# A change to a kernel

A Trainium2 kernel in Tile. Each change is traced through the code before it is run; then its result is given, and at the end why.

## The inputs

From the reference program:

~~~python
D_MODEL = 1024
BATCH = 1
SEQ = 1024
DEPTH = 2
PLE_DIM = 256
EPS = 1e-6
MLA_HEADS = 4
MLA_Q_RANK = 384
MLA_KV_RANK = 256
MLA_NOPE = 128
MLA_ROPE = 64
MLA_V = 128
MLA_WIDTH = MLA_HEADS * MLA_V
ROPE_THETA = 10000.0
Q_BLOCK = 128
GLA_HEADS = 4
GLA_DK = 64
GLA_DV = 128
GLA_WIDTH = GLA_HEADS * GLA_DV
GLA_GATE_RANK = 16
GLA_TAU = 16.0
GLA_CHUNK = 64
D_MIX = MLA_WIDTH + GLA_WIDTH
IN_SPLITS = (
    MLA_Q_RANK,
    MLA_KV_RANK,
    MLA_ROPE,
    MLA_WIDTH,
    GLA_HEADS * GLA_DK,
    GLA_HEADS * GLA_DK,
    GLA_WIDTH,
    GLA_GATE_RANK,
    GLA_GATE_RANK,
    GLA_WIDTH,
)
D_IN = sum(IN_SPLITS)
kernel_name = "hymba_mla_gla_bidir_encoder"
_drawn_inputs = setup_inputs
def setup_inputs(seed: int = 0) -> dict:
    key = jax.random.key(seed)
    ks = jax.random.split(key, 24)
    nrm = lambda k, shape, fan_in: jax.random.normal(k, shape, jnp.float32) * fan_in ** -0.5
    gain = lambda k, shape: 1.0 + 0.02 * jax.random.normal(k, shape, jnp.float32)
    L = DEPTH
    x = jax.random.normal(ks[0], (BATCH, SEQ, D_MODEL), jnp.float32)
    p = jax.random.normal(ks[1], (DEPTH, BATCH, SEQ, PLE_DIM), jnp.float32)
    offs = jax.random.randint(ks[2], (BATCH, 1), 0, 1024, dtype=jnp.int32)
    positions = offs + jnp.arange(SEQ, dtype=jnp.int32)[None, :]
    return {
        "x": x,
        "p": p,
        "positions": positions,
        "ln_mix": gain(ks[3], (L, D_MODEL)),
        "w_in": nrm(ks[4], (L, D_MODEL, D_IN), D_MODEL),
        "mla_q_norm": gain(ks[5], (L, MLA_Q_RANK)),
        "w_uq": nrm(ks[6], (L, MLA_Q_RANK, MLA_HEADS * (MLA_NOPE + MLA_ROPE)), MLA_Q_RANK),
        "mla_kv_norm": gain(ks[7], (L, MLA_KV_RANK)),
        "w_ukv": nrm(ks[8], (L, MLA_KV_RANK, MLA_HEADS * (MLA_NOPE + MLA_V)), MLA_KV_RANK),
        "gla_w_gate_fwd": nrm(ks[9], (L, GLA_GATE_RANK, GLA_HEADS * GLA_DK), GLA_GATE_RANK),
        "gla_b_gate_fwd": 0.1 * jax.random.normal(ks[10], (L, GLA_HEADS * GLA_DK), jnp.float32),
        "gla_w_gate_bwd": nrm(ks[11], (L, GLA_GATE_RANK, GLA_HEADS * GLA_DK), GLA_GATE_RANK),
        "gla_b_gate_bwd": 0.1 * jax.random.normal(ks[12], (L, GLA_HEADS * GLA_DK), jnp.float32),
        "gla_out_norm": gain(ks[13], (L, GLA_DV)),
        "w_out": nrm(ks[14], (L, D_MIX, D_MODEL), D_MIX),
        "ple_norm": gain(ks[15], (L, D_MODEL)),
        "w_ple_gate": nrm(ks[16], (L, D_MODEL, D_MODEL), D_MODEL),
        "w_ple_proj": nrm(ks[17], (L, PLE_DIM, D_MODEL), PLE_DIM),
        "final_norm": gain(ks[18], (D_MODEL,)),
    }
def setup_inputs(seed=0):
    import zlib
    import numpy as np
    out = dict(_drawn_inputs(seed))
    spreads = {}
    factors = {'ln_mix': 2.869,
     'mla_q_norm': 8.0,
     'mla_kv_norm': 8.0,
     'gla_b_gate_fwd': 3.733,
     'gla_b_gate_bwd': 3.884,
     'gla_out_norm': 5.47,
     'ple_norm': 195.749,
     'final_norm': 24.372}
    for name, (base, spread) in spreads.items():
        noise = np.random.default_rng([zlib.crc32(name.encode()), seed]).standard_normal(out[name].shape)
        drawn = base * np.exp(spread * noise) if base else spread * noise
        out[name] = __import__('jax').numpy.asarray(drawn.astype(out[name].dtype))
    for name, factor in factors.items():
        out[name] = (out[name] * factor).astype(out[name].dtype)
    return out
~~~

## The kernel

This version passes the check below.

~~~python
from contextlib import ExitStack
import numpy as np
import concourse.bass as bass
import concourse.tile as tile
from concourse import mybir
from concourse._compat import with_exitstack
from concourse.masks import make_identity
F32 = mybir.dt.float32
F32R = mybir.dt.float32r
I32 = mybir.dt.int32
U32 = mybir.dt.uint32
AF = mybir.ActivationFunctionType
ALU = mybir.AluOpType
AX = mybir.AxisListType
PSUM = bass.MemoryType.PSUM
P = 128
S = 1024
D = 1024
DEPTH = 2
HC = 512
EPS = 1e-6
NH = 4
CH = 64
NCH = S // CH
TAU = 16.0
SCALE = 192.0 ** -0.5
T_SMALL, T_GQ, T_GK, T_GV, T_CKV, T_CQ, T_GG, T_GA = 0, 1, 3, 5, 9, 11, 14, 18
N_IN = 22
TAIL = (slice(0, 736), slice(736, 1024))
KEEP = (4, 5, 6, 7)
V_LN, V_QN, V_KVN, V_ON, V_PN, V_BG, V_LAYER = 0, 8, 11, 13, 14, 22, 26
V_FIN = DEPTH * V_LAYER
V_INV = V_FIN + 8
NV = V_INV + 1
BUFS = (41, 3, 2, 5)
WTAG = "aux"
ORDER = ("K0 R0 Q0 G0+ Z0 V0 K1 S0 Z1 V1 O0 S1 Q1 D0 Z2 G1 G2 P0 O1 S2 C0 Z3 D1 C1 N0 D2 O2 S3 G3 M0 A0 O3 X0 A1 E0 A2 A3+ H0 k0 T0 s0 v0 H2 k1+ s1 k2 b0 H1 k3 s2 y1 b1 H3+ s3 b2 v1 s4 y0 y3 b3 y2 s5 b4 w0 w1+ s6 w2 b5 w3+ s7 w4 b6 w5+ s8 w6 w7 b7",
         "Q0 K0 Z0 V0 S0 Z1 V1 S1 Q1 K1 Z2 G0 O0 S2 G1 Z3 G2+ C0 O1 D0 O2 S3 G3 C1 N0 D1 D2+ O3 M0 X0 A0 A1 E0 A2 k0 y2 H0 A3 T0 s0 v0 H3 k1+ s1 H1 b0 H2 s2 k2 b1 s3 y0 k3+ b2 v1 s4 y3 y1 b3 s5 b4 w0 w1+ s6 w2+ b5 w3 s7 w4 b6 w5+ s8 w6+ w7 b7")
ENG = dict(at="V", qi="V", qb="P", og="P", gate="P", sq="V", kT="A", put="A", o="A", ple="A", hadd="V")
TCKW = {"schedule_with_timeline_sim": True}
@with_exitstack
def hybrid_encoder(ctx: ExitStack, tc: tile.TileContext, xT, pT, pos, vecs, w_in, wq, wk, wv,
                   wz, w_out, w_gate, w_proj, outT, dbg=None):
    nc = tc.nc
    dbg = dbg or {}
    cp = ctx.enter_context(tc.tile_pool(name="const", bufs=1))
    wp = ctx.enter_context(tc.tile_pool(name="wp", bufs=2))
    rp = ctx.enter_context(tc.tile_pool(name="rp", bufs=BUFS[0]))
    sp = ctx.enter_context(tc.tile_pool(name="sp", bufs=BUFS[1]))
    pp = ctx.enter_context(tc.tile_pool(name="pp", bufs=2, space=PSUM))
    def dram(shape, name):
        return tc.dram_tile(shape, F32, name=name)
    ident = cp.tile([P, P], F32, name="ident")
    make_identity(nc, ident)
    ones = cp.tile([P, 1], F32, name="ones")
    nc.vector.memset(ones, 1.0)
    ones_r = cp.tile([P, P], F32R, name="ones_r")
    nc.vector.memset(ones_r.bitcast(F32), 1.0)
    mask = cp.tile([P, 2, CH], F32, name="mask")
    wide = cp.tile([P, P], F32, name="wide")
    for d, sgn in ((0, 1), (1, -1)):
        nc.vector.memset(wide, 1.0)
        nc.gpsimd.affine_select(out=wide, in_=wide, pattern=[[sgn, P]], compare_op=ALU.is_ge,
                                fill=0.0, base=0, channel_multiplier=-sgn)
        for half in (slice(0, CH), slice(CH, P)):
            nc.vector.tensor_copy(mask[half, d], wide[half, half])
    rmask = cp.tile([P, S], mybir.dt.bfloat16, name="rmask")
    nc.gpsimd.memset(rmask, 1.0)
    nc.gpsimd.memset(rmask.rearrange("p (n c) -> p n c", c=CH)[:, :, 0:1], 0.0)
    vec = cp.tile([P, NV], F32, name="vec")
    def bank2(tag="mm"):
        return pp.tile([P, 2, HC], F32, tag=tag, name="ps")
    def on(site):
        return {"P": nc.gpsimd, "V": nc.vector}[ENG[site]]
    def copy(site, dst, src):
        if ENG[site] == "A":
            nc.scalar.activation(dst, src, AF.Copy)
        else:
            nc.vector.tensor_copy(dst, src)
    other = [False]
    first = [True]
    def pick(tag):
        return {"mm": "aux", "aux": "mm"}[tag] if other[0] else tag
    def flat(t):
        return t.rearrange("p a b -> p (a b)")
    def st(shape=(P, S), dt=F32, name="st"):
        return sp.tile(list(shape), dt, tag="st", name=name)
    def mt(dt=F32, name="mt"):
        return rp.tile([P, S], dt, tag="r", name=name)
    def dump(name, ap):
        if name in dbg:
            nc.sync.dma_start(dbg[name], ap)
    def split(hi, lo, src, scale=None):
        if scale is not None:
            nc.scalar.activation(hi, src, AF.Copy, scale=scale)
            nc.vector.scalar_tensor_tensor(lo, src, scale, hi.bitcast(F32), op0=ALU.mult, op1=ALU.subtract)
            return
        nc.scalar.activation(hi, src, AF.Copy)
        nc.vector.tensor_tensor(lo, src, hi.bitcast(F32), op=ALU.subtract)
    def split_gain(hi, lo, src, g):
        nc.scalar.activation(hi, src, AF.Copy, scale=g)
        nc.vector.scalar_tensor_tensor(lo, src, g, hi.bitcast(F32), op0=ALU.mult, op1=ALU.subtract)
    def load_split(src, n, dst=None):
        raw = wp.tile([P, HC], F32, tag="wr", name="wr", bufs=BUFS[2])
        hi, lo = dst or (wp.tile([P, HC], F32R, tag=t, name=t, bufs=BUFS[3]) for t in ("wh", "wl"))
        with tc.high_priority():
            nc.sync.dma_start(raw[:, :n], src)
        nc.scalar.activation(hi[:, :n], raw[:, :n], AF.Copy)
        if first[0]:
            nc.gpsimd.tensor_tensor(lo[:, :n], raw[:, :n], hi[:, :n].bitcast(F32), op=ALU.subtract)
        else:
            nc.scalar.activation(lo[:, :n], raw[:, :n], AF.Copy, scale=-1.0)
            nc.gpsimd.dma_start(lo[:, :n], src, accum_op=ALU.add)
        return hi, lo
    def load_w8(src, keep=False):
        ops = []
        if keep:
            whole = mt(F32R, "kwh"), mt(F32R, "kwl")
        for half in range(2):
            c = slice(half * HC, (half + 1) * HC)
            hi, lo = load_split(src[:, c], HC, [t[:, c] for t in whole] if keep else None)
            ops += [(hi[:, k * P:(k + 1) * P], lo[:, k * P:(k + 1) * P]) for k in range(4)]
        return ops
    def mm3(ps, ws, xs):
        n = len(ws)
        for i, ((wh, wl), (xh, xl)) in enumerate(zip(ws, xs)):
            for j, (a, b) in enumerate(((wh, xh), (wl, xh), (wh, xl))):
                for c in range(2):
                    nc.tensor.matmul(ps[:, c, :], lhsT=a, rhs=b[:, c * HC:(c + 1) * HC],
                                     start=(i == 0 and j == 0), stop=(i == n - 1 and j == 2))
    def rstd(acc, width, n=S, tmp=st, res=mt, col=None):
        if isinstance(acc, tuple):
            mat, parts = ones_r.bitcast(F32), acc
        else:
            mat, parts = ones_r, (tmp(dt=F32R, name="sqh"), tmp(dt=F32R, name="sql"))
            split(parts[0][:, :n], parts[1][:, :n], acc)
        ps = flat(bank2("aux"))
        for c in range(0, n, HC):
            w = slice(c, min(c + HC, n))
            for i, part in enumerate(parts):
                nc.tensor.matmul(ps[:, w], lhsT=mat, rhs=part[:, w], start=(i == 0), stop=(i == len(parts) - 1))
        r = res(name="rstd")
        nb = n // 32
        nc.vector.transpose(r[:, :n], ps[:, :n])
        a = cp.tile([P, 32], F32, tag="nwa", name="nwa", bufs=2)[:, :nb]
        y = cp.tile([P, 32], F32, tag="nwy", name="nwy", bufs=2)[:, :nb]
        t = cp.tile([P, 32], F32, tag="nwt", name="nwt", bufs=2)[:, :nb]
        nc.vector.tensor_scalar(a, r[:, :n].rearrange("p (b i) -> p b i", i=32)[:, :, 0], 0.5 / width, 0.5 * EPS,
                                op0=ALU.mult, op1=ALU.add)
        nc.vector.tensor_scalar(y.bitcast(I32), a.bitcast(I32), 1, None, op0=ALU.arith_shift_right)
        nc.vector.tensor_scalar(y.bitcast(I32), y.bitcast(I32), -1.0, float(0x5F3759DF - 2 ** 22 - 2 ** 31),
                                op0=ALU.mult, op1=ALU.add)
        for _ in range(3):
            nc.vector.tensor_tensor(t, y, y, op=ALU.mult)
            nc.vector.tensor_tensor(t, t, a, op=ALU.mult)
            nc.vector.scalar_tensor_tensor(y, t, -1.5, y, op0=ALU.add, op1=ALU.mult)
        if col is not None:
            for g in range(4):
                nc.vector.tensor_copy(col[g * 32:(g + 1) * 32], y.rearrange("p (b g) -> p g b", g=4)[g * 32:(g + 1) * 32, g])
        nc.vector.transpose(r[:, :n], y.unsqueeze(2).to_broadcast((P, nb, 32)))
        return r
    class SquareSum:
        def __init__(self):
            self.acc = None
        def add(self, t, eng=None):
            if self.acc is None:
                self.acc = mt(name="acc")
                nc.scalar.activation(self.acc, t, AF.Square)
            else:
                q = st(name="sq")
                nc.scalar.activation(q, t, AF.Square)
                (eng or on("sq")).tensor_tensor(self.acc, self.acc, q, op=ALU.add)
    projd = [dram([8, P, S], f"projd{i}") for i in range(DEPTH)]
    h1d = dram([8, P, S], "h1d")
    cosd = dram([32, S], "cosd")
    sind = dram([32, S], "sind")
    def ple_projection(i):
        ops = []
        for k in range(2):
            raw = st(name="praw")
            hi, lo = mt(F32R, name="ph"), mt(F32R, name="pl")
            n = HC if (i, k) == (0, 0) else S
            for c in range(0, S, n):
                with ExitStack() as first:
                    if n == HC:
                        first.enter_context(tc.high_priority())
                    nc.sync.dma_start(raw[:, c:c + n], pT[i, k][:, c:c + n])
                split(hi[:, c:c + n], lo[:, c:c + n], raw[:, c:c + n])
            ops.append((hi, lo))
        for g in range(4):
            hi, lo = load_split(w_proj[i, g], HC)
            for c in range(2):
                ps = bank2()
                mm3(ps, [(hi[:, (k * 2 + c) * P:(k * 2 + c + 1) * P],
                          lo[:, (k * 2 + c) * P:(k * 2 + c + 1) * P]) for k in range(2)], ops)
                o = st(name="po")
                copy("ple", o, flat(ps))
                nc.sync.dma_start(projd[i][g * 2 + c], o)
    def rotary_tables():
        n = S // 4
        work = mt(name="rot")
        kk, ang, *rs = (work[:, i * n:(i + 1) * n] for i in range(4))
        posi = kk.bitcast(I32)
        for b in range(4):
            nc.sync.dma_start(posi[b * 32:(b + 1) * 32], pos[:, b * n:(b + 1) * n].to_broadcast((32, n)))
        nc.vector.tensor_copy(ang, posi)
        nc.vector.tensor_scalar(ang, ang, vec[:, V_INV:V_INV + 1], None, op0=ALU.mult)
        MAGIC = 12582912.0
        TWO_PI = 2.0 * np.pi
        C1 = 6.28125
        C2 = float(np.float32(np.round((TWO_PI - C1) * 2 ** 20) / 2 ** 20))
        C3 = float(np.float32(TWO_PI - C1 - C2))
        for r, dst, quarter in zip(rs, (sind, cosd), (0.0, 0.25)):
            nc.vector.tensor_scalar(kk, ang, 1.0 / TWO_PI, quarter, op0=ALU.mult, op1=ALU.add)
            nc.vector.tensor_scalar(kk, kk, MAGIC, None, op0=ALU.add)
            nc.vector.tensor_scalar(kk, kk, -MAGIC, None, op0=ALU.add)
            nc.vector.scalar_tensor_tensor(r, kk, -C1, ang, op0=ALU.mult, op1=ALU.add)
            nc.vector.scalar_tensor_tensor(r, kk, -C2, r, op0=ALU.mult, op1=ALU.add)
            nc.vector.scalar_tensor_tensor(r, kk, -C3, r, op0=ALU.mult, op1=ALU.add)
            if quarter:
                nc.vector.tensor_scalar(r, r, float(np.pi / 2), None, op0=ALU.add)
            nc.vector.tensor_scalar(r, r, 3.1415925, -3.1415925, op0=ALU.min, op1=ALU.max)
            nc.scalar.activation(r, r, AF.Sin)
            for b in range(4):
                nc.sync.dma_start(dst[:, b * n:(b + 1) * n], r[b * 32:(b + 1) * 32])
    ple_projection(0)
    nc.sync.dma_start(vec, vecs)
    xs = []
    sq = SquareSum()
    for k in range(8):
        raw = mt(name="xraw")
        nc.sync.dma_start(raw, xT[k])
        hi, lo = mt(F32R, "x0h"), mt(F32R, "x0l")
        split_gain(hi, lo, raw, vec[:, V_LN + k:V_LN + k + 1])
        sq.add(raw, nc.gpsimd if k % 2 else nc.vector)
        xs.append((hi, lo))
    for L in range(DEPTH):
        vb = L * V_LAYER
        def gv(off, j):
            return vec[:, vb + off + j:vb + off + j + 1]
        gad = dram([4, P, S], f"gad{L}")
        ygd = dram([4, P, S], f"ygd{L}")
        rc = cp.tile([P, 8], F32, tag="rc", name="rc", bufs=2)
        r_x = rstd(sq.acc, D, col=rc)
        afb = mt(name="afb").rearrange("p (d t c) -> p d t c", d=2, c=CH)
        nc.gpsimd.memset(afb, 0.0)
        wzr = st(name="wzr")[0:32, 0:HC]
        wzt = mt(F32R, name="wzt")[:, 0:HC]
        nc.sync.dma_start(wzr, wz[L])
        nc.scalar.activation(wzt[0:32], wzr, AF.Copy)
        nc.scalar.activation(wzt[32:64], wzr, AF.Copy)
        nc.vector.tensor_tensor(wzt[64:96], wzr, wzt[0:32].bitcast(F32), op=ALU.subtract)
        def in_tile(t, tag="mm"):
            ps = bank2(pick(tag))
            mm3(ps, load_w8(w_in[L, t]), xs)
            return ps
        def in_small():
            ps = in_tile(T_SMALL)
            o = mt(name="small")
            nc.vector.tensor_tensor(o[0:32], flat(ps)[0:32], r_x[0:32], op=ALU.mult)
            lr = mt(F32R, name="lr")
            nc.scalar.activation(lr[0:32], o[0:32], AF.Copy)
            nc.vector.tensor_tensor(lr[32:64], o[0:32], lr[0:32].bitcast(F32), op=ALU.subtract)
            nc.scalar.activation(lr[64:96], o[0:32], AF.Copy)
            nc.vector.tensor_tensor(o[64:128], flat(ps)[64:128], r_x[64:128], op=ALU.mult)
            return o, lr
        def in_qk(t, j, scale, tag="mm"):
            ps = flat(in_tile(t + j, tag))
            pair = (mt(name="gqk0"), mt(name="gqk1"))
            for o, own, other in ((pair[0], slice(0, CH), slice(CH, P)), (pair[1], slice(CH, P), slice(0, CH))):
                nc.vector.scalar_tensor_tensor(o[own], ps[own], scale, r_x[own], op0=ALU.mult, op1=ALU.mult)
                nc.sync.dma_start(o[other], o[own])
            return pair
        def in_v(pair):
            ps = [flat(bank2(tag)).rearrange("p (t c) -> p t c", c=2 * P) for tag in ("mm", "aux")]
            for b in range(4):
                src = w_in[L, T_GV + 2 * pair + b // 2]
                hi, lo = load_split(src[:, (b % 2) * HC:(b % 2 + 1) * HC], HC)
                for k in (2 * b, 2 * b + 1):
                    c = slice((k % 2) * 2 * P, (k % 2 + 1) * 2 * P)
                    for t in range(8):
                        tok = slice(t * P, (t + 1) * P)
                        for n, (x_, w_) in enumerate(((xs[k][0], hi), (xs[k][0], lo), (xs[k][1], hi))):
                            nc.tensor.matmul(ps[t // 4][:, t % 4, :], lhsT=x_[:, tok], rhs=w_[:, c],
                                             start=(k == 0 and n == 0 and t % 2 == 0),
                                             stop=(k == 7 and n == 2 and t % 2 == 1))
            res = []
            for half in range(2):
                v = mt(name="gv").rearrange("p (t c) -> p t c", c=2 * P)
                nc.vector.tensor_tensor(v, ps[half], rc[:, half * 4:half * 4 + 4].unsqueeze(2).to_broadcast((P, 4, 2 * P)),
                                        op=ALU.mult)
                res.append(v)
            return [[res[t // 4][:, t % 4, h * P:(h + 1) * P] for t in range(8)] for h in range(2)]
        def in_gate(t, j, tile=st):
            ps = in_tile(t + j)
            o = tile(name="gate")
            nc.vector.tensor_tensor(o, flat(ps), r_x, op=ALU.mult)
            nc.scalar.activation(o, o, AF.Silu)
            return o
        def in_ga(j):
            nc.sync.dma_start(gad[j], in_gate(T_GA, j))
        def gla_decay(h, q2, k2):
            ps = bank2("aux")
            for c in range(2):
                nc.tensor.matmul(ps[:, c, :], lhsT=wzt[0:96, h * P:(h + 1) * P], rhs=lr[0:96, c * HC:(c + 1) * HC],
                                 start=True, stop=True)
            z, a = mt(name="z"), mt(name="a")
            bg = gv(V_BG, h)
            nc.scalar.activation(z, flat(ps), AF.Identity, bias=bg)
            nc.scalar.activation(a, flat(ps), AF.Abs, bias=bg)
            nc.scalar.activation(a, a, AF.Exp, scale=-1.0)
            nc.scalar.activation(a, a, AF.Ln, bias=1.0)
            nc.vector.scalar_tensor_tensor(z, z, 0.0, a, op0=ALU.min, op1=ALU.subtract)
            b = mt(name="b")
            nc.vector.tensor_tensor_scan(b[0:CH], rmask[0:CH], z[0:CH], 0.0, op0=ALU.mult, op1=ALU.add)
            nc.vector.tensor_tensor_scan(b[CH:P, ::-1], rmask[CH:P], z[CH:P, ::-1], 0.0, op0=ALU.mult, op1=ALU.add)
            b3 = b.rearrange("p (n c) -> p n c", c=CH)
            ref = cp.tile([P, NCH], F32, tag="ref", name="ref", bufs=2)
            last = cp.tile([P, NCH], F32, tag="last", name="last", bufs=2)
            for rows, ri, li in ((slice(0, CH), CH // 2 - 1, CH - 1), (slice(CH, P), CH // 2, 0)):
                nc.vector.tensor_copy(ref[rows], b3[rows, :, ri])
                nc.vector.tensor_copy(last[rows], b3[rows, :, li])
            d = mt(name="d")
            nc.vector.tensor_tensor(d.rearrange("p (n c) -> p n c", c=CH), b3,
                                    ref.unsqueeze(2).to_broadcast((P, NCH, CH)), op=ALU.subtract)
            nc.vector.tensor_tensor(ref, last, ref, op=ALU.subtract)
            nc.scalar.activation(ref, ref, AF.Exp, scale=1.0 / TAU)
            nc.scalar.activation(last, last, AF.Exp, scale=1.0 / TAU)
            beta, alpha = ref, last
            qi = mt(name="qi")
            nc.scalar.activation(qi, d, AF.Exp, scale=1.0 / TAU)
            nc.scalar.activation(d, d, AF.Exp, scale=-1.0 / TAU)
            nc.scalar.activation(b, b, AF.Exp, scale=1.0 / TAU)
            nc.vector.tensor_tensor(d, d, k2, op=ALU.mult)
            nc.vector.tensor_tensor(k2.rearrange("p (n c) -> p n c", c=CH), d.rearrange("p (n c) -> p n c", c=CH),
                                    beta.unsqueeze(2).to_broadcast((P, NCH, CH)), op=ALU.mult)
            on("qi").tensor_tensor(qi, qi, q2, op=ALU.mult)
            on("qb").tensor_tensor(b, b, q2, op=ALU.mult)
            return qi, d, b, k2, alpha
        def gla_state(h, v, dec):
            qi, ki, qb, ks_, alpha = dec
            fp = flat(bank2("aux"))
            for t in range(8):
                nc.tensor.transpose(out=fp[:, t * P:(t + 1) * P], in_=ks_[:, t * P:(t + 1) * P], identity=ident)
            kT = mt(name="kT")
            copy("kT", kT, fp)
            kT = kT.rearrange("p (a b) -> p a b", b=P)
            s0, s1 = (mt(name=n).rearrange("p (n c) -> p n c", c=P) for n in ("s0", "s1"))
            nc.gpsimd.memset(s0[0:CH, 0, :], 0.0)
            nc.gpsimd.memset(s1[CH:P, 7, :], 0.0)
            for half in range(2):
                pu = bank2("aux")
                for j in range(8):
                    c = half * 8 + j
                    rows = slice((c % 2) * CH, (c % 2) * CH + CH)
                    nc.tensor.matmul(pu[:, j % 2, (j // 2) * P:(j // 2 + 1) * P], lhsT=kT[rows, c // 2, :],
                                     rhs=v[c // 2][rows], start=True, stop=True)
                u4 = pu.rearrange("p b (n c) -> p n b c", c=P)
                def put(dst, src):
                    copy("put", dst, src)
                if half == 0:
                    put(s0[0:CH, 1:7, :].rearrange("p (n b) c -> p n b c", b=2), u4[0:CH, 0:3])
                    put(s0[0:CH, 7, :], u4[0:CH, 3, 0, :])
                    put(s1[0:CH, 0, :], u4[0:CH, 3, 1, :])
                    put(s0[CH:P, 0, :], u4[CH:P, 0, 1, :])
                    put(s0[CH:P, 1:7, :].rearrange("p (n b) c -> p n b c", b=2), u4[CH:P, 1:4])
                else:
                    put(s1[CH:P, 1:7, :].rearrange("p (n b) c -> p n b c", b=2), u4[CH:P, 1:4])
                    put(s1[CH:P, 0, :], u4[CH:P, 0, 1, :])
                    put(s0[CH:P, 7, :], u4[CH:P, 0, 0, :])
                    put(s1[0:CH, 1:7, :].rearrange("p (n b) c -> p n b c", b=2), u4[0:CH, 0:3])
                    put(s1[0:CH, 7, :], u4[0:CH, 3, 0, :])
            def state(c):
                return (s0, s1)[c // 8][:, c % 8, :]
            for c in range(1, NCH - 1):
                e = NCH - 1 - c
                for rows, m, n in ((slice(0, CH), c, c + 1), (slice(CH, P), e, e - 1)):
                    nc.vector.scalar_tensor_tensor(state(n)[rows], state(m)[rows], alpha[rows, m:m + 1],
                                                   state(n)[rows], op0=ALU.mult, op1=ALU.add)
            fa = bank2("aux")
            for t in range(8):
                for d in range(2):
                    rows = slice(d * CH, (d + 1) * CH)
                    for b in range(2):
                        c = slice((2 * t + b) * CH, (2 * t + b + 1) * CH)
                        nc.tensor.matmul(fa[b * CH:(b + 1) * CH, d, t * CH:(t + 1) * CH], lhsT=ki[rows, c],
                                         rhs=qi[rows, c], start=True, stop=True)
            nc.vector.copy_predicated(afb, mask.bitcast(U32).unsqueeze(2).to_broadcast((P, 2, 8, CH)),
                                      fa.rearrange("p d (t c) -> p d t c", c=CH))
            at = mt(name="at")[:, :HC]
            on("at").tensor_tensor(at.rearrange("p (t c) -> p t c", c=CH), afb[:, 0], afb[:, 1], op=ALU.add)
            return state, at
        def gla_out(h, v, qb, state, at, gg):
            fo = bank2("aux")
            halves = (slice(0, CH), slice(CH, P))
            for n in range(NCH):
                c = slice(n // 2 * CH, (n // 2 + 1) * CH)
                for w in halves:
                    nc.tensor.matmul(fo[w, n % 2, c], lhsT=state(n)[:, w], rhs=qb[:, n * CH:(n + 1) * CH],
                                     start=(n < 2), stop=False)
            for t in range(8):
                c = slice(t * CH, (t + 1) * CH)
                for b, rows in enumerate(halves):
                    for w in halves:
                        nc.tensor.matmul(fo[w, b, c], lhsT=v[t][rows, w], rhs=at[rows, c],
                                         start=False, stop=(t == 7))
            fo = fo.rearrange("p b (t c) -> p b t c", c=CH)
            def spread(t):
                return t.rearrange("p (t b c) -> p b t c", b=2, c=CH)
            o, o2 = mt(name="o"), mt(name="o2")
            copy("o", spread(o), fo)
            nc.scalar.activation(spread(o2), fo, AF.Square)
            r = rstd(o2, P, tmp=mt)
            nc.vector.scalar_tensor_tensor(o, o, gv(V_ON, 0), r, op0=ALU.mult, op1=ALU.mult)
            on("og").tensor_tensor(o, o, gg, op=ALU.mult)
            nc.sync.dma_start(ygd[h], o)
        def latent_tile(t, s2, tile=mt):
            ps = in_tile(t)
            o = tile(name="craw")
            nc.vector.tensor_tensor(o, flat(ps), r_x, op=ALU.mult)
            s2.add(o)
            return o
        def latent_norm(raws, s2, off, width):
            r = rstd(s2.acc, width)
            res = []
            for j, raw in enumerate(raws):
                nc.vector.scalar_tensor_tensor(raw, raw, gv(off, j), r, op0=ALU.mult, op1=ALU.mult)
                hi, lo = mt(F32R, "ch"), mt(F32R, "cl")
                split(hi, lo, raw)
                res.append((hi, lo))
            return res
        small, lr = in_small()
        qk, dec, vals, sa, gg = {}, {}, {}, {}, {}
        raws, sums, lat = {"C": [], "D": []}, {"C": SquareSum(), "D": SquareSum()}, {}
        def step(what, i):
            if what == "Q":
                qk["q", i] = in_qk(T_GQ, i, 64.0 ** -0.5)
            elif what == "K":
                qk["k", i] = in_qk(T_GK, i, 1.0, "mm" if i else "aux")
            elif what == "Z":
                dec[i] = gla_decay(i, qk["q", i // 2][i % 2], qk["k", i // 2][i % 2])
            elif what == "V":
                vals[2 * i], vals[2 * i + 1] = in_v(i)
            elif what == "S":
                sa[i] = gla_state(i, vals[i], dec[i])
            elif what == "O":
                gla_out(i, vals[i], dec[i][2], *sa[i], gg[i])
            elif what == "G":
                gg[i] = in_gate(T_GG, i, mt)
            elif what in "CD":
                raws[what].append(latent_tile((T_CKV if what == "C" else T_CQ) + i, sums[what]))
            elif what == "N":
                lat["C"] = latent_norm(raws["C"], sums["C"], V_KVN, 256)
            elif what == "M":
                lat["D"] = latent_norm(raws["D"], sums["D"], V_QN, 384)
            elif what == "A":
                in_ga(i)
            elif what == "R":
                rotary_tables()
            elif what == "P":
                ple_projection(1)
            elif what == "X":
                q_pairs()
            elif what == "E":
                rotary_key()
            elif what == "H":
                q_head(i)
            elif what == "T":
                rotary_queries()
        def q_tile(j, tag):
            hi, lo = load_split(wq[L, j], 3 * P)
            ps = bank2(pick(tag))
            mm3(ps, [(hi[:, k * P:(k + 1) * P], lo[:, k * P:(k + 1) * P]) for k in range(3)], lat["D"])
            return ps
        xx, ksl, qn, qs = [], [], {}, []
        def q_pairs():
            xx.extend((q_tile(NH, "aux"), q_tile(NH + 1, "aux")))
            cs = mt(name="cos"), mt(name="sin")
            for t, src in zip(cs, (cosd, sind)):
                for b in range(4):
                    nc.sync.dma_start(t[b * 32:(b + 1) * 32], src)
            xx.extend(cs)
        def rotary_key():
            cos, sin = xx[2:]
            t1, t2 = mt(name="t1"), mt(name="t2")
            k1, k2 = slice(64, 96), slice(96, 128)
            nc.vector.tensor_tensor(t1[0:32], small[k1], cos[k1], op=ALU.mult)
            nc.vector.tensor_tensor(t2[0:32], small[k2], sin[k2], op=ALU.mult)
            nc.vector.tensor_tensor(t1[32:64], small[k1], sin[k1], op=ALU.mult)
            nc.vector.tensor_tensor(t2[32:64], small[k2], cos[k2], op=ALU.mult)
            nc.vector.tensor_tensor(t1[0:32], t1[0:32], t2[0:32], op=ALU.subtract)
            nc.vector.tensor_tensor(t1[32:64], t1[32:64], t2[32:64], op=ALU.add)
            ks, kl = mt(F32R, "ks"), mt(F32R, "kl")
            nc.scalar.activation(ks[0:64], t1[0:64], AF.Copy)
            nc.scalar.activation(ks[64:128], t1[0:64], AF.Copy)
            for half in (slice(0, 64), slice(64, 128)):
                nc.vector.tensor_tensor(kl[half], t1[0:64], ks[0:64].bitcast(F32), op=ALU.subtract)
            ksl.extend((ks, kl))
        def q_head(h):
            ps = q_tile(h, "mm")
            qh, ql = mt(F32R, "qh"), mt(F32R, "ql")
            split(qh, ql, flat(ps), SCALE)
            qn[h] = (qh, ql)
        def rotary_queries():
            cos, sin = xx[2:]
            rot = []
            for j in range(2):
                t1, t2 = mt(name="t1"), mt(name="t2")
                nc.vector.tensor_tensor(t1, flat(xx[0]), sin if j else cos, op=ALU.mult)
                nc.vector.tensor_tensor(t2, flat(xx[1]), cos if j else sin, op=ALU.mult)
                nc.vector.tensor_tensor(t1, t1, t2, op=ALU.add if j else ALU.subtract)
                hi, lo = mt(F32R, "rh"), mt(F32R, "rl")
                split(hi, lo, t1, SCALE)
                rot.append((hi, lo))
            qs.extend(mt(F32R, "qs") for h in range(NH))
            for h in range(NH):
                for j in range(2):
                    for part, base in zip(rot[j], (0, 64)):
                        nc.sync.dma_start(qs[h][base + 32 * j:base + 32 * j + 32].bitcast(F32),
                                          part[h * 32:(h + 1) * 32].bitcast(F32))
        ym = {}
        def make_k(h):
            hi, lo = load_split(wk[L, h], 2 * P)
            ps = bank2(pick("mm"))
            mm3(ps, [(hi[:, k * P:(k + 1) * P], lo[:, k * P:(k + 1) * P]) for k in range(2)], lat["C"])
            kh, kll = mt(F32R, "kh"), mt(F32R, "kll")
            split(kh, kll, flat(ps))
            return kh, kll
        def make_v(pair):
            hi, lo = load_split(wv[L, pair], 4 * P)
            ckv = lat["C"]
            vs = []
            for half in range(2):
                ps = flat(bank2(pick("mm"))).rearrange("p (t c) -> p t c", c=2 * P)
                for tt in range(4):
                    t = half * 4 + tt
                    tc_ = slice(t * P, (t + 1) * P)
                    n = 0
                    for k in range(2):
                        kc = slice(k * 2 * P, (k + 1) * 2 * P)
                        for a, b in ((ckv[k][0], hi), (ckv[k][1], hi), (ckv[k][0], lo)):
                            nc.tensor.matmul(ps[:, tt, :], lhsT=a[:, tc_], rhs=b[:, kc],
                                             start=(n == 0), stop=(n == 5))
                            n += 1
                vh, vl = mt(F32R, "vh"), mt(F32R, "vl")
                split(vh, vl, ps.rearrange("p t c -> p (t c)"))
                vs.append((vh, vl))
            return [[[x[:, (t % 4) * 2 * P + j * P:(t % 4) * 2 * P + (j + 1) * P] for x in vs[t // 4]]
                     for t in range(8)] for j in range(2)]
        def score_rows(h, c, b, part):
            (kh, kll), (ks, kl) = kk[h], ksl
            qb = slice((4 * c + b) * P, (4 * c + b + 1) * P)
            qh, ql = (t[:, qb] for t in qn[h])
            qr = qs[h][:, qb]
            ps = bank2("mm" if (h, c) == (0, 0) and b > 1 else "aux")
            for j in range(2):
                kc = slice(j * HC, (j + 1) * HC)
                ops = ((qh, kh), (ql, kh), (qh, kll), (qr, ks), (qr, kl))
                for n, (a, x) in enumerate(ops):
                    nc.tensor.matmul(ps[:, j, :], lhsT=a, rhs=x[:, kc], start=(n == 0), stop=(n == len(ops) - 1))
            top, sums, es = part
            m = top[:, b:b + 1]
            e = mt(name="sc")
            with tc.high_priority():
                nc.vector.tensor_reduce(m, flat(ps), axis=AX.X, op=ALU.max, negate=True)
                nc.scalar.activation(e, flat(ps), AF.Exp, bias=m, accum_out=sums[:, b:b + 1])
            nc.vector.reciprocal(sums[:, b:b + 1], sums[:, b:b + 1])
            nc.gpsimd.tensor_scalar(e, e, sums[:, b:b + 1], None, op0=ALU.mult)
            es.append(e)
        def new_part():
            return (cp.tile([P, 4], F32, tag="top", name="top", bufs=3),
                    cp.tile([P, 4], F32, tag="sums", name="sums", bufs=4), [])
        def turn(part, pc, halves):
            ps = bank2("mm")
            for j in range(2):
                kt = slice((2 * pc + j) * P, (2 * pc + j + 1) * P)
                for b, e in enumerate(part[2]):
                    nc.tensor.transpose(out=ps[:, j, b * P:(b + 1) * P], in_=e[:, kt], identity=ident)
            hi, lo = mt(F32R, "eh"), mt(F32R, "el")
            split(hi, lo, flat(ps))
            halves.append((hi, lo))
        def attend(h, c, part, halves, vv):
            cs = slice(c * HC, (c + 1) * HC)
            if c == 0:
                ym[h] = mt(name="ym")
            po = bank2("mm")
            ops = []
            for pc, (hi, lo) in enumerate(halves):
                for j in range(2):
                    vh, vl = vv[2 * pc + j]
                    w = slice(j * HC, (j + 1) * HC)
                    ops += [(vh, hi[:, w]), (vl, hi[:, w]), (vh, lo[:, w])]
            for n, (a, b) in enumerate(ops):
                nc.tensor.matmul(po[:, 0, :], lhsT=a, rhs=b, start=(n == 0), stop=(n == len(ops) - 1))
            g = st(name="oq")[:, :HC]
            nc.sync.dma_start(g, gad[h, :, cs])
            y = ym[h][:, cs]
            nc.vector.tensor_tensor(y, po[:, 0, :], g, op=ALU.mult)
        def w_part(w, half):
            hi, lo = load_split(w[:, half * HC:(half + 1) * HC], HC)
            return [(hi[:, k * P:(k + 1) * P], lo[:, k * P:(k + 1) * P]) for k in range(4)]
        def out_part(t, half, tag):
            ps = bank2(pick(tag))
            mm3(ps, w_part(w_out[L, t], half), ys[4 * half:4 * half + 4])
            if t in hs:
                old = hs[t]
            else:
                old = st(name="hold")
                nc.sync.dma_start(old, xT[t] if L == 0 else h1d[t])
                hs[t] = mt(name="h")
            nc.vector.tensor_tensor(hs[t], flat(ps), old, op=ALU.add)
            return hs[t]
        hs = {}
        kk, vs, pending = {}, [], {}
        ys = [None] * 8
        for w in ORDER[L].split():
            u = int(w[1])
            other[0] = w.endswith("+")
            h, c = divmod(u, 2)
            if w == "Q0":
                first[0] = False
            if w[0].isupper():
                step(w[0], u)
            elif w[0] == "k":
                kk[u] = make_k(u)
            elif w[0] == "v":
                vs += make_v(u)
            elif w[0] == "s":
                part, halves = new_part(), []
                for b in range(4):
                    if u < 8:
                        score_rows(h, c, b, part)
                    if u:
                        turn(pending[u - 1][0], b, pending[u - 1][1])
                pending[u] = part, halves
            elif w[0] == "b":
                attend(h, c, *pending.pop(u), vs[h])
            elif w[0] == "y":
                raw = st(name="yraw")
                nc.sync.dma_start(raw, ygd[u])
                hi, lo = mt(F32R, "yh"), mt(F32R, "yl")
                split(hi, lo, raw)
                ys[4 + u] = (hi, lo)
            elif w[0] == "w":
                out_part(u, 1, WTAG)
        other[0] = False
        for j in range(4):
            hi, lo = mt(F32R, "yh"), mt(F32R, "yl")
            split(hi, lo, ym[j])
            ys[j] = (hi, lo)
        gh = []
        sq = SquareSum()
        for t in range(8):
            if t not in hs:
                out_part(t, 1, "aux")
            h_ = out_part(t, 0, "mm")
            hi, lo = mt(F32R, "hh"), mt(F32R, "hl")
            split_gain(hi, lo, h_, gv(V_PN, t))
            sq.add(h_)
            gh.append((hi, lo))
        r_h = rstd(sq.acc, D)
        last_layer = L == DEPTH - 1
        if not last_layer:
            xs = []
            sq = SquareSum()
            for t in range(8):
                ps = bank2()
                mm3(ps, load_w8(w_gate[L, t]), gh)
                g = st(name="gt")
                nc.vector.tensor_tensor(g, flat(ps), r_h, op=ALU.mult)
                nc.scalar.activation(g, g, AF.Sigmoid)
                pj = st(name="pj")
                nc.sync.dma_start(pj, projd[L][t])
                on("gate").tensor_tensor(g, g, pj, op=ALU.mult)
                on("hadd").tensor_tensor(hs[t], hs[t], g, op=ALU.add)
                nc.sync.dma_start(h1d[t], hs[t])
                sq.add(hs[t])
                hi, lo = mt(F32R, "xh"), mt(F32R, "xl")
                g1 = vec[:, V_LAYER * (L + 1) + V_LN + t:V_LAYER * (L + 1) + V_LN + t + 1]
                split_gain(hi, lo, hs[t], g1)
                xs.append((hi, lo))
        else:
            kept, later = {}, []
            def finish(t, w, r, o=None):
                hw = hs[t][:, w]
                o = hw if o is None else o[:, :w.stop - w.start]
                nc.vector.scalar_tensor_tensor(o, hw, vec[:, V_FIN + t:V_FIN + t + 1], r, op0=ALU.mult, op1=ALU.mult)
                nc.sync.dma_start(outT[t][:, w], o)
            for w in TAIL:
                n = w.stop - w.start
                k = -(-n // HC)
                m = n // k
                def cut(t):
                    return t.rearrange("p (c m) -> p c m", m=m)
                last_block = w.stop == S
                acc = mt(name="acc")[:, :n]
                todo = [t for t in range(8) if t not in kept] + list(kept)
                for at, t in enumerate(todo):
                    ps = bank2("aux" if at % 2 else "mm")[:, :k, :m]
                    ws = kept[t] if t in kept else load_w8(w_gate[L, t], t in KEEP)
                    if t in KEEP:
                        kept[t] = ws
                    for i in range(8):
                        for j, (a, b) in enumerate(((ws[i][0], gh[i][0]), (ws[i][1], gh[i][0]),
                                                    (ws[i][0], gh[i][1]))):
                            for c in range(k):
                                nc.tensor.matmul(ps[:, c, :], lhsT=a, rhs=cut(b[:, w])[:, c, :],
                                                 start=(i == 0 and j == 0), stop=(i == 7 and j == 2))
                    g = st(name="gt")[:, :n]
                    nc.vector.tensor_tensor(cut(g), ps, cut(r_h[:, w]), op=ALU.mult)
                    nc.scalar.activation(g, g, AF.Sigmoid)
                    pj = mt(name="pj")[:, :n]
                    nc.sync.dma_start(pj, projd[L][t][:, w])
                    nc.vector.tensor_tensor(g, g, pj, op=ALU.mult)
                    hw = hs[t][:, w]
                    nc.vector.tensor_tensor(hw, hw, g, op=ALU.add)
                    if at == 0:
                        nc.scalar.activation(acc, hw, AF.Square)
                    else:
                        nc.scalar.activation(g, hw, AF.Square)
                        if at < 7 or not last_block:
                            nc.vector.tensor_tensor(acc, acc, g, op=ALU.add)
                    if later:
                        finish(*later.pop(0), st(name="fin"))
                if last_block:
                    r = rstd((acc, g), D, n=n)
                    for t in todo:
                        finish(t, w, r[:, :n])
                else:
                    r = rstd(acc, D, n=n)
                    later = [(t, w, r[:, :n]) for t in todo]
def lay_out(x, p, positions, ln_mix, w_in, mla_q_norm, w_uq, mla_kv_norm, w_ukv, gla_w_gate_fwd,
            gla_b_gate_fwd, gla_w_gate_bwd, gla_b_gate_bwd, gla_out_norm, w_out, ple_norm,
            w_ple_gate, w_ple_proj, final_norm):
    A = lambda a: np.asarray(a)
    x, p, w_in, w_uq, w_ukv, w_out = A(x), A(p), A(w_in), A(w_uq), A(w_ukv), A(w_out)
    w_ple_gate, w_ple_proj = A(w_ple_gate), A(w_ple_proj)
    f32 = np.float32
    xT = np.ascontiguousarray(x[0].T).reshape(8, P, S)
    pT = np.ascontiguousarray(p[:, 0].transpose(0, 2, 1)).reshape(DEPTH, 2, P, S)
    pos = A(positions).reshape(1, S).astype(np.int32)
    def tiles(w, n):
        k, c = w.shape[0] // P, w.shape[1] // n
        return w.reshape(k, P, n, c).transpose(2, 1, 0, 3).reshape(n, P, k * c)
    o = np.cumsum([0, 384, 256, 64, 512, 256, 256, 512, 16, 16, 512])
    cols = {n: np.arange(o[i], o[i + 1]) for i, n in enumerate(
        ("cq", "ckv", "kr", "ga", "gq", "gk", "gv", "lf", "lb", "gg"))}
    perm = np.concatenate([cols[n] for n in ("gq", "gk", "gv", "ckv", "cq", "gg", "ga")])
    w_in_t = np.zeros((DEPTH, N_IN, P, 8 * P), f32)
    small = np.zeros((DEPTH, D, P), f32)
    small[:, :, :32] = w_in[:, :, np.concatenate([cols["lf"], cols["lb"]])]
    small[:, :, 64:] = w_in[:, :, cols["kr"]]
    wq_t = np.zeros((DEPTH, NH + 2, P, 3 * P), f32)
    wk_t = np.zeros((DEPTH, NH, P, 2 * P), f32)
    wv_t = np.zeros((DEPTH, 2, P, 4 * P), f32)
    wz = np.zeros((DEPTH, 32, NH * P), f32)
    wo_t = np.zeros((DEPTH, 8, P, 8 * P), f32)
    wg_t = np.zeros((DEPTH, 8, P, 8 * P), f32)
    wp_t = np.zeros((DEPTH, 4, P, 4 * P), f32)
    vecs = np.zeros((P, NV), f32)
    for i in range(DEPTH):
        w_in_t[i, 0:1] = tiles(small[i], 1)
        w_in_t[i, 1:] = tiles(w_in[i][:, perm], N_IN - 1)
        w_in_t[i, T_GV:T_GV + 4] = tiles(w_in[i][:, cols["gv"]], 2).reshape(2, P, 2, 8 * P).transpose(0, 2, 1, 3).reshape(
            4, P, 8 * P)
        u = w_uq[i].reshape(384, NH, 192)
        wq_t[i, :NH] = tiles(np.ascontiguousarray(u[:, :, :P]).reshape(384, NH * P), NH)
        wq_t[i, NH:NH + 1] = tiles(np.ascontiguousarray(u[:, :, P:P + 32]).reshape(384, P), 1)
        wq_t[i, NH + 1:] = tiles(np.ascontiguousarray(u[:, :, P + 32:]).reshape(384, P), 1)
        kv = w_ukv[i].reshape(256, NH, 2 * P)
        wk_t[i] = tiles(np.ascontiguousarray(kv[:, :, :P]).reshape(256, NH * P), NH)
        wv_t[i] = tiles(np.ascontiguousarray(kv[:, :, P:]).reshape(256, NH * P), 2)
        for h in range(NH):
            c = slice(h * CH, (h + 1) * CH)
            wz[i, 0:16, h * P:h * P + CH] = A(gla_w_gate_fwd)[i][:, c]
            wz[i, 16:32, h * P + CH:(h + 1) * P] = A(gla_w_gate_bwd)[i][:, c]
            vecs[0:CH, i * V_LAYER + V_BG + h] = A(gla_b_gate_fwd)[i][c]
            vecs[CH:P, i * V_LAYER + V_BG + h] = A(gla_b_gate_bwd)[i][c]
        wo_t[i] = tiles(w_out[i], 8)
        wg_t[i] = tiles(w_ple_gate[i], 8)
        wp_t[i] = tiles(w_ple_proj[i], 4)
        for off, g in ((V_LN, ln_mix), (V_QN, mla_q_norm), (V_KVN, mla_kv_norm), (V_ON, gla_out_norm),
                       (V_PN, ple_norm)):
            gg = A(g)[i].reshape(-1, P).T
            vecs[:, i * V_LAYER + off:i * V_LAYER + off + gg.shape[1]] = gg
    vecs[:, V_FIN:V_FIN + 8] = A(final_norm).reshape(8, P).T
    inv = (10000.0 ** (-np.arange(32) / 32)).astype(f32)
    vecs[:, V_INV] = np.tile(inv, 4)
    return dict(xT=xT, pT=pT, pos=pos, vecs=vecs, w_in=w_in_t, wq=wq_t, wk=wk_t, wv=wv_t, wz=wz,
                w_out=wo_t, w_gate=wg_t, w_proj=wp_t)
def kernel(**inputs):
    import concourse.bacc as bacc
    from concourse.bass_utils import run_bass_kernel_spmd
    arrays = {f"in_{k}": np.ascontiguousarray(v) for k, v in lay_out(**inputs).items()}
    nc = bacc.Bacc("TRN2", target_bir_lowering=False, num_devices=1)
    args = {k[3:]: nc.dram_tensor(k, v.shape, mybir.dt.from_np(v.dtype), kind="ExternalInput").ap()
            for k, v in arrays.items()}
    out = nc.dram_tensor("out_0", (8, P, S), F32, kind="ExternalOutput").ap()
    with tile.TileContext(nc, **TCKW) as tc:
        hybrid_encoder(tc, **args, outT=out)
    r = run_bass_kernel_spmd(nc, [arrays], core_ids=[0])
    got = r.results[0]["out_0"].reshape(D, S)
    return np.ascontiguousarray(got.T).reshape(1, S, D)
~~~

## The check

Each version is built for the chip and then run in the instruction-level simulator with its race detector on. The run must end, and the outputs must be finite and agree with the reference within bounds. A version can fail by a data race, a semaphore race, a deadlock, NaN or inf, wrong values, a read of memory that it has not written, or a refusal by the build. The simulator fills memory that was never written with NaN and refuses most reads of bytes that still belong to an earlier tile. Tile gives a tile its slot at its first write; tiles of one tag take their slots in the order in which the code first writes them, while other ready work may be reordered; a deadlock over slots is found when the kernel is built. The race detector takes semaphore waits and drains, with what follows from them, as order. Queue order serves between TensorE's matmuls and transposes, except in the row-tile case below; on another engine it does not order a compute instruction's write after an earlier compute instruction's read, whatever the distance. It also counts as data races, when nothing orders them, two engines on one PSUM bank and 32-partition quadrant, reads included; two matmuls from different row tiles of one tiling mode into one bank and quadrant; and two Pool instructions in which different Q7 cores both read or both write the same 16 partitions, the cores being counted from each operand's start partition. A wait on an engine's compute instruction covers its earlier compute instructions. Most reads of SBUF or PSUM bytes last written under another tensor's name are refused, padding included.

## Change 1, to the kernel above

~~~diff
--- before.py
+++ after.py
@@ -325,8 +325,9 @@
                                     ref.unsqueeze(2).to_broadcast((P, NCH, CH)), op=ALU.subtract)
             nc.vector.tensor_tensor(ref, last, ref, op=ALU.subtract)
             nc.scalar.activation(ref, ref, AF.Exp, scale=1.0 / TAU)
-            nc.scalar.activation(last, last, AF.Exp, scale=1.0 / TAU)
-            beta, alpha = ref, last
+            beta, alpha = ref, cp.tile([P, NCH], F32, tag="alpha", name="alpha", bufs=2)
+            nc.scalar.activation(alpha[0:CH], last[0:CH], AF.Exp, scale=1.0 / TAU)
+            nc.scalar.activation(alpha[CH:P, ::-1], last[CH:P], AF.Exp, scale=1.0 / TAU)
             qi = mt(name="qi")
             nc.scalar.activation(qi, d, AF.Exp, scale=1.0 / TAU)
             nc.scalar.activation(d, d, AF.Exp, scale=-1.0 / TAU)
@@ -346,8 +347,7 @@
             copy("kT", kT, fp)
             kT = kT.rearrange("p (a b) -> p a b", b=P)
             s0, s1 = (mt(name=n).rearrange("p (n c) -> p n c", c=P) for n in ("s0", "s1"))
-            nc.gpsimd.memset(s0[0:CH, 0, :], 0.0)
-            nc.gpsimd.memset(s1[CH:P, 7, :], 0.0)
+            nc.gpsimd.memset(s0[:, 0, :], 0.0)
             for half in range(2):
                 pu = bank2("aux")
                 for j in range(8):
@@ -358,25 +358,26 @@
                 u4 = pu.rearrange("p b (n c) -> p n b c", c=P)
                 def put(dst, src):
                     copy("put", dst, src)
+                def six(s, rows, step):
+                    return (s[rows, 1:7, :] if step > 0 else s[rows, 6:0:-1, :]).rearrange("p (n b) c -> p n b c", b=2)
+                f, w = slice(0, CH), slice(CH, P)
                 if half == 0:
-                    put(s0[0:CH, 1:7, :].rearrange("p (n b) c -> p n b c", b=2), u4[0:CH, 0:3])
-                    put(s0[0:CH, 7, :], u4[0:CH, 3, 0, :])
-                    put(s1[0:CH, 0, :], u4[0:CH, 3, 1, :])
-                    put(s0[CH:P, 0, :], u4[CH:P, 0, 1, :])
-                    put(s0[CH:P, 1:7, :].rearrange("p (n b) c -> p n b c", b=2), u4[CH:P, 1:4])
+                    put(six(s0, f, 1), u4[f, 0:3])
+                    put(s0[f, 7, :], u4[f, 3, 0, :])
+                    put(s1[f, 0, :], u4[f, 3, 1, :])
+                    put(s1[w, 7, :], u4[w, 0, 1, :])
+                    put(six(s1, w, -1), u4[w, 1:4])
                 else:
-                    put(s1[CH:P, 1:7, :].rearrange("p (n b) c -> p n b c", b=2), u4[CH:P, 1:4])
-                    put(s1[CH:P, 0, :], u4[CH:P, 0, 1, :])
-                    put(s0[CH:P, 7, :], u4[CH:P, 0, 0, :])
-                    put(s1[0:CH, 1:7, :].rearrange("p (n b) c -> p n b c", b=2), u4[0:CH, 0:3])
-                    put(s1[0:CH, 7, :], u4[0:CH, 3, 0, :])
+                    put(six(s0, w, -1), u4[w, 1:4])
+                    put(s0[w, 7, :], u4[w, 0, 1, :])
+                    put(s1[w, 0, :], u4[w, 0, 0, :])
+                    put(six(s1, f, 1), u4[f, 0:3])
+                    put(s1[f, 7, :], u4[f, 3, 0, :])
             def state(c):
                 return (s0, s1)[c // 8][:, c % 8, :]
             for c in range(1, NCH - 1):
-                e = NCH - 1 - c
-                for rows, m, n in ((slice(0, CH), c, c + 1), (slice(CH, P), e, e - 1)):
-                    nc.vector.scalar_tensor_tensor(state(n)[rows], state(m)[rows], alpha[rows, m:m + 1],
-                                                   state(n)[rows], op0=ALU.mult, op1=ALU.add)
+                nc.vector.scalar_tensor_tensor(state(c + 1), state(c), alpha[:, c:c + 1], state(c + 1),
+                                               op0=ALU.mult, op1=ALU.add)
             fa = bank2("aux")
             for t in range(8):
                 for d in range(2):
@@ -391,25 +392,23 @@
             on("at").tensor_tensor(at.rearrange("p (t c) -> p t c", c=CH), afb[:, 0], afb[:, 1], op=ALU.add)
             return state, at
         def gla_out(h, v, qb, state, at, gg):
-            fo = bank2("aux")
+            fo = flat(bank2("aux")), flat(bank2("mm"))
             halves = (slice(0, CH), slice(CH, P))
             for n in range(NCH):
-                c = slice(n // 2 * CH, (n // 2 + 1) * CH)
-                for w in halves:
-                    nc.tensor.matmul(fo[w, n % 2, c], lhsT=state(n)[:, w], rhs=qb[:, n * CH:(n + 1) * CH],
-                                     start=(n < 2), stop=False)
+                c = slice(n * CH, (n + 1) * CH)
+                for d, rows in enumerate(halves):
+                    for w in halves:
+                        nc.tensor.matmul(fo[d][w, c], lhsT=state(NCH - 1 - n if d else n)[rows, w], rhs=qb[rows, c],
+                                         start=(n % 8 == 0), stop=False)
             for t in range(8):
-                c = slice(t * CH, (t + 1) * CH)
                 for b, rows in enumerate(halves):
                     for w in halves:
-                        nc.tensor.matmul(fo[w, b, c], lhsT=v[t][rows, w], rhs=at[rows, c],
-                                         start=False, stop=(t == 7))
-            fo = fo.rearrange("p b (t c) -> p b t c", c=CH)
-            def spread(t):
-                return t.rearrange("p (t b c) -> p b t c", b=2, c=CH)
+                        nc.tensor.matmul(fo[b][w, (2 * t + b) * CH:(2 * t + b + 1) * CH], lhsT=v[t][rows, w],
+                                         rhs=at[rows, t * CH:(t + 1) * CH], start=False, stop=(t % 4 == 3))
             o, o2 = mt(name="o"), mt(name="o2")
-            copy("o", spread(o), fo)
-            nc.scalar.activation(spread(o2), fo, AF.Square)
+            copy("o", o, fo[0])
+            nc.vector.tensor_tensor(o, fo[1], o, op=ALU.add)
+            nc.scalar.activation(o2, o, AF.Square)
             r = rstd(o2, P, tmp=mt)
             nc.vector.scalar_tensor_tensor(o, o, gv(V_ON, 0), r, op0=ALU.mult, op1=ALU.mult)
             on("og").tensor_tensor(o, o, gg, op=ALU.mult)
~~~

### Trace

1. The hunks in order.
- Hunk 1, `gla_decay`: new tag "alpha" in `cp`, [128,16] fp32, bufs=2. Two ScalarE Exp read `last`; the lower half is written with `::-1`.
- Hunk 2, `gla_state`: two half memsets become one, `s0[:, 0, :]`.
- Hunk 3: the `put` targets of rows 64..127 are mirrored; the recurrence becomes 14 full-height operations.
- Hunk 4, `gla_out`: `fo` becomes two PSUM tiles, tags "aux" and "mm"; state matmuls split into row halves; new start and stop flags; a copy, a VectorE add and a Square from SBUF.

2. `alpha` values. Rows 0..63: column c holds chunk c. Rows 64..127: column c holds chunk 15-c. Both halves are written before any read. `last` is written by the `tensor_copy` lines and read by `tensor_tensor(ref, last, ref...)` earlier; Tile orders these.

3. Do two "alpha" slots suffice? `alpha` is written in Z and read in S. Layer 0 runs Z0 S0 Z1 S1 Z2 S2 Z3 S3; layer 1 runs Z0 S0 Z1 S1 Z2 S2 Z3 S3 as well. At most one is unread when the next is written. The growth is 128 bytes per partition, so no sum is formed.

4. The puts. Chunk c = half*8+j lands at `pu[:, j % 2, (j // 2) * P...]`, so `u4[:, n, b]` is j = 2n+b. Backward position p must hold the old state(15-p), which was seeded with U(16-p).
- half 0: `s1[w, 7]` is p=15 and needs U1; `u4[w, 0, 1]` is j=1. Correct.
- `six(s1, w, -1)` walks indices 6..1, p=14..9, needing U2..U7; `u4[w, 1:4]` is j=2..7. Correct.
- half 1: `six(s0, w, -1)` is p=6..1, needing U10..U15; j=2..7 gives c=10..15. Correct.
- `s0[w, 7]` is p=7 and needs U9, j=1. `s1[w, 0]` is p=8 and needs U8, j=0. Correct.
- p=0 is the memset. All 16 positions are written on both halves; the forward puts are unchanged. The reversed view has steps -256, -128, 1 inside one partition row.

5. The recurrence. Trip c=1: state(2) = state(1)*alpha[:,1] + state(2). Backward this is old state(13) = old state(14)*alpha(14) + U14, the old trip with m=14, n=13. Trip c=7 crosses from s0 to s1: p=8 = old state(7) from old state(8) and alpha(8), column 7 = chunk 8. Trip c=14: old state(0) from old state(1) and alpha(1). All inputs start at partition 0. The values match.

6. State matmuls in `gla_out`. For d=1, chunk n reads position 15-n, which is old state(n). The old single matmul summed over 128 rows; now rows 0..63 go to `fo[0]`, rows 64..127 to `fo[1]`, and the final add restores the sum. `lhsT` and `rhs` both start at `rows.start`. Each output is 64 columns wide, within one bank.

7. Written-bits. `c = n*64`: n=0..7 fall in bank 0, n=8..15 in bank 1. `start=(n % 8 == 0)` fires at n=0 and n=8 for each d and each w. The Trainium skill, "PSUM — Partial Sum Buffer", states that a first matmul clears the bits of the whole bank on the quadrants it writes, and that later ones overwrite where the bit is clear. With w=0:64 quadrants 0-1 are cleared, with w=64:128 quadrants 2-3, so neither clears the other. n=1..7 overwrite their own columns. n=8 touches bank 1 only.

8. Intra-chunk matmuls. Chunk 2t+b goes to `fo[b]` at columns (2t+b)*64, already written by step 6, so it accumulates. t=0: fo[0] columns 0..63, fo[1] 64..127. t=3: 384..447 and 448..511, bank 0, stop set. t=7: 896..959 and 960..1023, bank 1, stop set. Each chunk receives its intra term once across the two tiles. Columns come out in token order, so `spread` is rightly gone.

9. Do two row tiles meet in one bank and quadrant? Into `fo[0]`: state matmuls with d=0 use rows 0..63, intra matmuls with b=0 use rows 0..63. Into `fo[1]`: d=1 and b=1 both use rows 64..127. Each tile sees one row tile, all in the 64x64 shape. The two tiles are live together under different tags, so their banks differ, and queue order serves within each.

10. Readers of PSUM. ScalarE copies `fo[0]` (ENG "o" is "A") into `o`. VectorE reads `fo[1]` and `o`: one PSUM input, one SBUF input, fp32. The Trainium skill, same page, allows one PSUM tensor input. The engines read different tiles. The Square reads `o` after the add, and the later `scalar_tensor_tensor(o, o, ...)` depends on `r`, which depends on `o2`; the write of `o` follows the Square's read through that chain.

11. PSUM slots. The pool has two tags, two slots each, two banks per tile: 8 banks, unchanged. The new demand is one "mm" slot in each O step. Which tiles are held across steps? Only `xx[0]` and `xx[1]`, both from `q_tile(..., "aux")` at X0, read at T0. X0 has no "+", so both are "aux".
- Layer 1: O3 precedes M0 and X0. No O step lies between X0 and T0.
- Layer 0: `O2 S3 G3 M0 A0 O3 X0`. O3 precedes X0 too.
The `bank2("aux")` of `rstd` in O3 is written before `xx` in code order, and needs one slot. `fo[0]` is released after the copy, which precedes the Square.

12. Can the "mm" write wait on something later? The last "mm" tiles before O0 in layer 0 include V0's `ps[0]` and V1's `ps[0]`. K1 also takes "mm". Each is read inside its own step by VectorE into an `mt` tile. `fo[1]` waits only for the release of an "mm" tile from an earlier step. It is released by the add, which needs `o`, an "r" slot the old code also took at that point. The "r" count of `gla_out` is unchanged: `o`, `o2`, the two `tmp`, `r`.

13. Does the new hold on "mm" join a cycle with the 41 "r" slots? The next "mm" tiles wait on the add, which waits on `o`. `o` waits on the release of an "r" tile. Code order is itself a valid schedule if at most 41 tiles are live there, and the live set at that line is unaltered. The scheduler's reordering is not printed; writes of one tag keep code order, so no later "r" tile takes the slot before `o`.

14. Neighbours and removed lines. The single memset on GpSimd covers 128 partitions from partition 0, each core on its own 16; the two half memsets are gone. The Pool neighbours are the "qb" product and the "og" product, both full height. The removed `stop` at t==7 carried no wait. The two new activations write disjoint partitions of `alpha`.

15. Weighing. Values agree in steps 2 to 8, no race appears in 9, 10 and 14, and no slot cycle in 11 to 13. The riskiest new access is the pair of row-tiled writes into PSUM, closed by `fo = flat(bank2("aux")), flat(bank2("mm"))` with `fo[d]` and `fo[b]` tied to `rows`. A residual doubt is the builder's handling of the reversed slice under `rearrange` and of the reversed ScalarE output, whose code is not printed. The version is expected to pass.

Verdict before the run: it passes the check (chance of passing: 77 in 100).

### Result

The version deadlocked.

~~~text
DeadlockException: Deadlock detected!
Tile wr_2393 (needed by I-2396, InstDMACopy from kernel.py::107) is waiting for a slot of tag 'wr' (without tag= or offset=, a tile's tag is its name) of pool 'wp' (bufs=2); all of that tag's slots are held by wr_2292, wr_2386.
Tile ph_1898 (needed by I-1901, InstActivation from kernel.py::98) is waiting for a slot of tag 'r' of pool 'rp' (bufs=41); all of that tag's slots are held by acc_1723, afb_373, at_1587, b_1114, b_1735, craw_1721, d_1744, gate_1822, gate_1888, gqk0_1006, gqk1_1007, gqk1_1653, gv_1360, gv_1362, gv_939, gv_941, lr_444, ph_1892, pl_1893, qi_1751, rstd_351, s0_1508, s1_1509, small_442, wzt_376, x0h_270, x0h_278, x0h_287, x0h_296, x0h_305, x0h_314, x0h_323, x0h_332, x0l_271, x0l_279, x0l_288, x0l_297, x0l_306, x0l_315, x0l_324, x0l_333.
Tile wh_2293 (needed by I-2296, InstActivation from kernel.py::108) is waiting for a slot of tag 'wh' (without tag= or offset=, a tile's tag is its name) of pool 'wp' (bufs=5); all of that tag's slots are held by wh_1904, wh_1943, wh_1982, wh_2021, wh_2286.
Tile wl_2294 (needed by I-2297, InstActivation from kernel.py::112) is waiting for a slot of tag 'wl' (without tag= or offset=, a tile's tag is its name) of pool 'wp' (bufs=5); all of that tag's slots are held by wl_1905, wl_1944, wl_1983, wl_2022, wl_2287.
Tile ps_1949 (needed by I-1950, InstMatmult from kernel.py::129) is waiting for a slot of tag 'mm' of pool 'pp' (bufs=2); all of that tag's slots are held by ps_1910, ps_1926.
If the tiles on a line above must be live at the same time, raise bufs= for their tag or give some of them another tag.
  line 798, in kernel: with tile.TileContext(nc, **TCKW) as tc:
~~~

## Trying a fix

The message shows `ph_1898` waiting for an "r" slot, 41 of 41 held; `ps_1949` waits behind `ps_1910` and `ps_1926`. In layer 0, `P0` precedes `O1`. Recounted, 39 "r" tiles are live before `P0`; `ph_1892`, `pl_1893` make 41, and the second pair would make 43. The old order passed because `O1`'s matmuls, needing only "aux", could run ahead and free `s0_1508`, `s1_1509`, `b_1114`, `at_1587`, `gv_939`, `gv_941`. Now `flat(bank2("mm"))` comes after the projection's "mm" tiles, which need the missing pair: a cycle. A repair must free those six tiles before `P0`. Moving `P0` behind `O1` does so and keeps both accumulators; putting `fo[1]` under "aux" would still rely on running ahead. In layer 1 the recount before `O0` to `O3` never exceeds 41.

~~~diff
--- before.py
+++ after.py
@@ -35,5 +35,5 @@
 BUFS = (41, 3, 2, 5)
 WTAG = "aux"
-ORDER = ("K0 R0 Q0 G0+ Z0 V0 K1 S0 Z1 V1 O0 S1 Q1 D0 Z2 G1 G2 P0 O1 S2 C0 Z3 D1 C1 N0 D2 O2 S3 G3 M0 A0 O3 X0 A1 E0 A2 A3+ H0 k0 T0 s0 v0 H2 k1+ s1 k2 b0 H1 k3 s2 y1 b1 H3+ s3 b2 v1 s4 y0 y3 b3 y2 s5 b4 w0 w1+ s6 w2 b5 w3+ s7 w4 b6 w5+ s8 w6 w7 b7",
+ORDER = ("K0 R0 Q0 G0+ Z0 V0 K1 S0 Z1 V1 O0 S1 Q1 D0 Z2 G1 G2 O1 P0 S2 C0 Z3 D1 C1 N0 D2 O2 S3 G3 M0 A0 O3 X0 A1 E0 A2 A3+ H0 k0 T0 s0 v0 H2 k1+ s1 k2 b0 H1 k3 s2 y1 b1 H3+ s3 b2 v1 s4 y0 y3 b3 y2 s5 b4 w0 w1+ s6 w2 b5 w3+ s7 w4 b6 w5+ s8 w6 w7 b7",
          "Q0 K0 Z0 V0 S0 Z1 V1 S1 Q1 K1 Z2 G0 O0 S2 G1 Z3 G2+ C0 O1 D0 O2 S3 G3 C1 N0 D1 D2+ O3 M0 X0 A0 A1 E0 A2 k0 y2 H0 A3 T0 s0 v0 H3 k1+ s1 H1 b0 H2 s2 k2 b1 s3 y0 k3+ b2 v1 s4 y3 y1 b3 s5 b4 w0 w1+ s6 w2+ b5 w3 s7 w4 b6 w5+ s8 w6+ w7 b7")
 ENG = dict(at="V", qi="V", qb="P", og="P", gate="P", sq="V", kT="A", put="A", o="A", ple="A", hadd="V")
~~~

`O1` now starts with 39 live "r" tiles, its matmuls release six, and it ends at 32. `P0` then reaches 36 of 41, and its "mm" tiles come after `fo[1]`. No data passes between the two steps, and no pool grows. The remaining risk is a fault hidden by the deadlock, in the reversed views or the row-split accumulation, since the simulator has not yet run them. The recount weighs towards a pass. Chance of passing: 86 in 100.

The patched version passed the check.

The run confirms that the deadlock is gone and that the row-split sums and reversed views agree with the reference, as far as the simulator goes; the patched version was not run on a chip. The patch cures the fault for the check and keeps all of the change. It gives up the place of `P0` before `O1`: the projection's "mm" and "r" tiles now follow those of `O1`. No run tested the layer 1 count by itself. The try's sentence "A repair must free those six tiles before `P0`" is too strong: with 39 live, two more free slots are enough for the second pair, and a repair that lets the matmuls of `O1` run ahead again would also break the cycle.

## Why change 1 failed

The check's own rule decides this: a tile gets its slot at its first write, and tiles of one tag are first written in code order. The order holds within a tag and, in this kernel, not between tags. Before the change `O1` took only "aux" for its matmuls, a tag that `P0` never uses, so nothing tied them to the projection. The second accumulator's "mm" tag supplied that tie.

On a chip. The build stops while the instructions are being ordered, so no program exists and nothing reaches a chip.

The trace in hindsight. Step 13 went wrong: "Code order is itself a valid schedule if at most 41 tiles are live there, and the live set at that line is unaltered." The count was never made, and an unaltered set was taken to be a fitting one. Walking `ORDER[0]` to `P0` gives 16 `xs` tiles, 5 layer-long tiles (`r_x`, `afb`, `wzt`, `small`, `lr`) and 18 more awaiting later steps.

Step 12 looked at the tiles before O0 alone and did not visit `P0 O1`. Its line "`fo[1]` waits only for the release of an "mm" tile from an earlier step" leaves out that `fo[1]` also comes after the earlier "mm" tiles in code order, and that earlier step could itself be waiting for O1. Step 15's "no slot cycle in 11 to 13" is therefore false. Steps 2 to 10 hold, and the patched version keeps the reversed views that step 15 doubted.

To carry over. When a change gives a step a tile of a tag it did not use before, visit every occurrence of that step in the order string and count the live tiles of each tight tag at the steps just before it. If the count exceeds bufs and that step is the one that frees the held tiles, the kernel relies on that step running ahead, and the new tag's code order can forbid it.
